# A change to a kernel

A Trainium2 kernel in raw Bass. Each change is traced through the code before it is run; then its result is given, and at the end why.

## The inputs

From the reference program:

~~~python
D_MODEL = 2048
BATCH = 1
SEQ = 256
DEPTH = 1
DEC_BATCH = 8
DEC_SEQ = 4
PAST_LEN = 2048
PAGE_SIZE = 128
D_MIX = D_MODEL
D_RG = D_MIX // 2
D_SC = D_MIX - D_RG
RG_HEADS = 16
RG_HEAD_DIM = D_RG // RG_HEADS
RG_CONV_W = 4
RG_C = 8.0
SC_GROUPS = 16
SC_CONV_W = 3
D_IN = 2 * D_RG + 3 * D_SC
N_MEM = 256
XA_HEADS = 4
XA_HEAD_DIM = D_MODEL // XA_HEADS
N_GROUPS = 4
EXPERTS_PER_GROUP = 4
N_EXPERTS = N_GROUPS * EXPERTS_PER_GROUP
TOP_K = 2
D_FF = D_MODEL // 4
EPS = 1e-6
kernel_name = "hymba_rglru_shortconv_memxattn_hmoe_step"
~~~

The reference program's inputs, by name, type and shape:

~~~text
x_prompt: float32 [1, 256, 2048]
x_sample: float32 [8, 4, 2048]
state_rglru_h: float32 [1, 8, 1024]
state_rglru_conv: float32 [1, 8, 3, 1024]
state_sconv: float32 [1, 8, 2, 1024]
cache_mem_k: float32 [1, 8, 256, 4, 512]
cache_mem_v: float32 [1, 8, 256, 4, 512]
mem_prompt: float32 [1, 256, 2048]
norm_mix: float32 [1, 2048]
w_in: float32 [1, 2048, 5120]
rg_conv_w: float32 [1, 4, 1024]
rg_conv_b: float32 [1, 1024]
rg_w_a: float32 [1, 16, 64, 64]
rg_b_a: float32 [1, 1024]
rg_w_x: float32 [1, 16, 64, 64]
rg_b_x: float32 [1, 1024]
rg_lambda: float32 [1, 1024]
sc_conv_w: float32 [1, 3, 1024]
norm_rg_out: float32 [1, 1024]
norm_sc_out: float32 [1, 1024]
w_out: float32 [1, 2048, 2048]
norm_xattn: float32 [1, 2048]
norm_mem: float32 [1, 2048]
xa_w_q: float32 [1, 2048, 2048]
xa_w_k: float32 [1, 2048, 2048]
xa_w_v: float32 [1, 2048, 2048]
xa_w_o: float32 [1, 2048, 2048]
norm_moe: float32 [1, 2048]
router_group_w: float32 [1, 2048, 4]
router_group_b: float32 [1, 4]
router_expert_w: float32 [1, 2048, 16]
router_expert_b: float32 [1, 16]
expert_w_gate: float32 [1, 16, 2048, 512]
expert_w_up: float32 [1, 16, 2048, 512]
expert_w_down: float32 [1, 16, 512, 2048]
norm_final: float32 [2048]
~~~

## The kernel

This version passes the check below. Parts that the changes do not touch are left out, as marked.

~~~python
import math
from contextlib import ExitStack
import numpy as np
import concourse.bass as bass
from concourse import mybir
ALU = mybir.AluOpType
ACT = mybir.ActivationFunctionType
AX = mybir.AxisListType
F32 = mybir.dt.float32
I32 = mybir.dt.int32
P = 128
D = 2048
DB = D // P
TP = 256
NB, ST = 8, 4
T = TP + NB * ST
RG = D // 2
# ... lines 18 to 20 left out
NH = 4
HB = DB // NH
NG, EG = 4, 4
NE = NG * EG
TOP_K = 2
# ... lines 26 to 33 left out
SLOTS = 8
TW = 512
KT = 4
C = 64
NJ = 2 * -(-((TOP_K * T + NE * (C - 1)) // C) // 2)
# ... lines 39 to 44 left out
    ROWS[_n] = _r
    _r += _c
# ... lines 47 to 53 stand in the diff
    TILE[_n] = _t
    _t += _c
UNIT, _u = {}, 0
for _n, _c in (("x", 3), ("mem", 2), ("pack", 1), ("x_stat", 1), ("mem_stat", 1), ("w_in", 8), ("gates", 2),
# ... lines 58 to 70 stand in the diff
    def __init__(self, sem):
        self.sem, self.n, self.i, self.per = sem, 0, None, 0
    def tick(self, ins, by=1):
        ins.then_inc(self.sem, by)
# ... lines 75 to 80 left out
        self.i, self.per, self.start = i, per, self.n
# ... lines 82 to 88 left out
def build(nc, a, o):
    ctx = ExitStack()
    with ctx:
        def sb(name, shape, dt=F32):
            return ctx.enter_context(nc.sbuf_tensor(name, shape, dt))
        def sem(name):
            return ctx.enter_context(nc.semaphore(name))
        ring = sb("ring", [P, SLOTS, KT * TW])
        xT = sb("xT", [P, DB, T])
        hT = sb("hT", [P, DB, T])
        mT = sb("mT", [P, DB, NM])
        kv_stage = sb("kv_stage", [P, 2, 2, TW])
        vec = sb("vec", [P, GB, NROWS])
        ident = sb("ident", [P, P])
        mean_d = sb("mean_d", [P, 32])
        mean_g = sb("mean_g", [P, 32])
        ones = sb("ones", [P, P])
        rstd = sb("rstd", [P, 2, T])
        small = sb("small", [P, 8, GB])
        consts = sb("consts", [P, 8])
        states = sb("states", [P, GB, NSTATE])
# ... lines 110 to 115 stand in the diff
        seq_mask = sb("seq_mask", [P, NB])
        loops = sb("loops", [1, 1], I32)
        A = sb("A", [P, 17100])
        def cut(at, *shape):
            n = math.prod(shape)
            v = A[:, at:at + n]
            if len(shape) == 2:
                v = v.rearrange("p (a b) -> p a b", b=shape[1])
            if len(shape) == 3:
                v = v.rearrange("p (a b c) -> p a b c", b=shape[1], c=shape[2])
            return v, at + n
        x_nat, at = cut(0, 3, D)
        mem_nat, at = cut(at, 2, D)
        pack, at = cut(at, RG)
        mem_sq, at = cut(at, DB, NM)
        rgx, at = cut(0, GB, XP)
        gelu, at = cut(at, GB, T)
        scb, at = cut(at, GB, T)
        usc, at = cut(at, GB, UP)
        xc, at = cut(at, GB, XO)
        HG = GB // 2
        gr, at = cut(at, HG, XO)
        gi, at = cut(at, HG, XO)
        ge, at = cut(at, HG, XO)
        gE, at = cut(at, HG, XO)
# ... lines 141 to 145 left out
        qT, at = cut(0, DB, T)
        kT, at = cut(at, DB, NM)
        pr, at = cut(at, 2 * NH, NM)
        pT, at = cut(at, 2, NH * TP)
        st, at = cut(at, 4, 2 * NH)
        o_nat, at = cut(at, TW)
        A_all, A = A, mT[:, :, :].rearrange("p a b -> p (a b)")
        lg, at = cut(0, 3, NG + NE)
        gt, at = cut(at, 3, 20 * 4)
        same_logit, at = cut(at, NG + NE)
        gate16, at = cut(at, 3, NE)
        mask16, at = cut(at, 3, NE)
# ... lines 158 to 166 stand in the diff
        silu, at = cut(at, TW)
        act_nat, at = cut(at, TW)
# ... lines 169 to 181 stand in the diff
        tile_used = sem("tile_used")
        unit_done = sem("unit_done")
        half_free = [sem("half0_free"), sem("half1_free")]
        x_loaded, mem_loaded, pack_loaded, wbd_loaded, wr_loaded = map(
            sem, ("x_loaded", "mem_loaded", "pack_loaded", "wbd_loaded", "wr_loaded"))
        consts_set, wbd_zeroed, wr_zeroed = map(sem, ("consts_set", "wbd_zeroed", "wr_zeroed"))
        partial_ready = sem("partial_ready")
        dve_step, pool_step = sem("dve_step"), sem("pool_step")
        squares_ready = sem("squares_ready")
        mem_sq_ready = sem("mem_sq_ready")
        h_ready = sem("h_ready")
# ... lines 193 to 195 left out
        clamp_ready, exp_ready, mult_in_ready, mult_ready, scanned = map(
            sem, ("clamp_ready", "exp_ready", "mult_in_ready", "mult_ready", "scanned"))
        kv_stored = [sem("kv_stored0"), sem("kv_stored1")]
        states_ready, states_stored = sem("states_ready"), sem("states_stored")
        max_ready, probs_scaled = sem("max_ready"), sem("probs_scaled")
# ... lines 201 to 206 stand in the diff
            return UNIT[("gates", "gates_b")[h]] + n
        def gain(name, b):
            return vec[:, b % GB, ROWS[name] + b // GB:ROWS[name] + b // GB + 1]
        def plus(n, i, per):
            return n if i is None else n + i * per
        def start_unit(pe, u, i=None, per=0):
            if u >= 2:
                pe.wait_ge(half_free[u % 2], plus(2 * (u // 2), i, per))
        def read_out(eng, u, i=None, per=0):
            eng.wait_ge(half_free[u % 2], plus(2 * (u // 2) + 2, i, per))
        def after_event(eng, e, i=None, per=0):
            eng.wait_ge(unit_done, plus(e + 1, i, per))
        def after_tile(eng, t, i=None, per=0):
            eng.wait_ge(tile_used, plus(t + 1, i, per))
        def bank(u, b):
            return ps[:, 4 * (u % 2) + b, :]
        def half(u, n=T, banks=4):
            return ps[:, 4 * (u % 2):4 * (u % 2) + banks, 0:n]
# ... lines 225 to 227 left out
            return x.rearrange("p (b k) n -> p b k n", k=4)
        def wait_tile(pe, t, i=None, per=8):
# ... lines 230 to 244 stand in the diff
        @block.sync
        def _(sp):
            sp.dma_start(x_nat[:, 0:2, :], a["x_prompt"][0].rearrange("(c p) d -> p c d", p=P)).then_inc(x_loaded, 16)
            sp.dma_start(x_nat[0:NB * ST, 2, :], a["x_sample"].rearrange("b t d -> (b t) d")).then_inc(x_loaded, 16)
            for name, rows in (("norm_mix", 2), ("norm_xattn", 2), ("norm_mem", 2), ("norm_moe", 2), ("rg_conv_w", CW),
# ... lines 250 to 252 left out
                src = a[name]
                if name == "norm_final":
                    src = src.rearrange("(r c) -> r c", c=RG)
                elif name.startswith("norm") and rows == 2:
                    src = src[0].rearrange("(r c) -> r c", c=RG)
# ... lines 258 to 273 left out
            def load_tile(t, dst, src, i=None, per=8):
                if t >= SLOTS:
                    v = t - SLOTS + 1
                    sp.wait_ge(tile_used, v if i is None else v + i * per)
                sp.dma_start(dst, src).then_inc(ring_loaded[t % SLOTS], 16)
# ... lines 279 to 310 left out
            sp.wait_ge(kv_stored[0], 16 * 4)
            sp.wait_ge(kv_stored[1], 16 * 4)
            prompt_tiles(t + 4 * NB - 4, 0)
# ... lines 314 to 341 stand in the diff
                    sp.dma_start(o["y_sample"].rearrange("b t d -> (b t) d"), y_nat[0:NB * ST, 2, :]
                                 ).then_inc(y_stored, 16)
            sp.wait_ge(y_stored, 16 * 3)
        @block.gpsimd
        def _(pool):
# ... lines 347 to 358 left out
            nc.gpsimd.affine_select(out=before[:, :], in_=ones[:, :], compare_op=ALU.is_gt, fill=0.0, base=0,
                                    pattern=[[1, P]], channel_multiplier=-1).then_inc(consts_set, 1)
            nc.gpsimd.iota(place_iota[:, :, :], pattern=[[0, 2], [1, C]], base=0, channel_multiplier=0,
                           allow_small_or_imprecise_dtypes=True).then_inc(consts_set, 1)
            nc.gpsimd.affine_select(out=seq_select[:, :], in_=ones[:, 0:NH * NB], compare_op=ALU.is_gt, fill=0.0, base=1,
                                    pattern=[[-ST, NH * NB]], channel_multiplier=1).then_inc(consts_set, 1)
# ... lines 365 to 370 stand in the diff
                    pool.dma_start(mem_out[n][:, :, g * TW:(g + 1) * TW], kv_stage[:, g % 2, :, :]
# ... lines 372 to 374 left out
            def out_rows(name, r0, n):
                dst = o[name][0]
                if len(dst.shape) == 3:
                    dst = dst.rearrange("b r c -> (b r) c")
# ... lines 379 to 387 left out
        def _(pe):
# ... lines 389 to 405 left out
            def stat(name, parts, squares, partial, i=None, per=0, groups=True):
                u = UNIT[name]
                start_unit(pe, u, i, per)
                for b, (w, sq, blocks, n) in enumerate(parts):
                    for k in blocks:
                        if groups and k % 4 == 0:
                            pe.wait_ge(squares, partial[0] + k // 4 + 1)
                        elif k == 0:
                            pe.wait_ge(squares, partial[0])
                        c = 32 * (k % 4)
                        m = mm(bank(u, b)[c:c + 32, 0:n], w[:, :], sq[:, k, :], start=(k < blocks[0] + 4),
                               stop=(k > blocks[-1] - 4))
                m.then_inc(unit_done, 1)
                pe.wait_ge(partial_ready, partial[1])
                for b, (w, sq, blocks, n) in enumerate(parts):
                    m = mm(bank(u, 2 + b)[:, 0:n], ones[:, :], rstd[:, partial[2] + b, 0:n], start=True, stop=True)
                m.then_inc(unit_done, 1)
# ... lines 423 to 565 left out
            m.then_inc(unit_done, 1)
            u = UNIT["logits"]
# ... lines 568 to 690 stand in the diff
                    m = nc.tensor.transpose(bank(u, b // 4)[0:rows, b % 4 * P:(b % 4 + 1) * P],
                                            hT[:, b, c * P:c * P + rows], ident[:, :])
                m.then_inc(unit_done, 1)
        @block.scalar
        def _(act):
            fn, copy = nc.scalar.activation, nc.scalar.copy
# ... lines 697 to 748 left out
            for n, name in enumerate(("w_k", "w_v")):
# ... lines 750 to 753 left out
                for g in range(4):
# ... lines 755 to 758 left out
                    copy(kv_stage[:, g % 2, :, :], half(u, TW, 2)).then_inc(half_free[u % 2], 2)
            u = UNIT["states"]
            after_event(act, EVENT["states"])
            act.wait_ge(kv_stored[0], 16 * 4)
# ... lines 763 to 771 stand in the diff
            for g in range(4):
                u = UNIT["w_q"] + g
                after_tile(act, TILE["w_q"] + 4 * g + 3)
                copy(qT[:, 4 * g:4 * g + 4, :], half(u)).then_inc(half_free[u % 2], 2)
# ... lines 776 to 793 left out
            for c in range(2):
                act.wait_ge(max_ready, NB + 1 + c)
                for h in range(NH):
                    n = NH * c + h
                    m = fn(pr[:, n, :], bank(u + c, h // 2)[:, h % 2 * NM:(h % 2 + 1) * NM], ACT.Exp,
                           bias=st[:, 1, n:n + 1], scale=SCALE, accum_out=st[:, 2, n:n + 1])
# ... lines 800 to 858 stand in the diff
                u = UNIT["y"] + c
                after_event(act, EVENT["y"] + c, n_loops, PE_EVENTS)
# ... lines 861 to 863 left out
        def _(dve):
            step = Count(dve_step)
            v = nc.vector
            tt, ts, stt = v.tensor_tensor, v.tensor_scalar, v.scalar_tensor_tensor
            def then(ins):
                step.tick(ins)
                dve.wait_ge(dve_step, step.value())
# ... lines 871 to 879 left out
            stt(out=small[:, 0, :], in0=lam, scalar=-1.0, in1=lam, op0=ALU.mult, op1=ALU.max).then_inc(lam_in, 1)
            def partial(name, count, banks, at=0, n=T, i=None):
                u = UNIT[name]
# ... lines 883 to 889 stand in the diff
                            op0=ALU.mult, op1=ALU.mult)
# ... lines 891 to 1097 left out
            def first_max(x, top, onehot, tmp):
                then(v.tensor_reduce(top, x, AX.X, ALU.max))
                then(tt(tmp, x, over(top, 4), ALU.is_equal))
                then(tt(tmp, tmp, w4.unsqueeze(1).broadcast_to([P, 3, 4]), ALU.mult))
# ... lines 1102 to 1119 stand in the diff
            tt(G(3), lg[:, :, 0:NG], over(G(0, 1), 4), ALU.subtract).then_inc(gate_in, 1)
            by_expert = gt[:, :, 4 * 5:4 * 9].rearrange("p c (g j) -> p c g j", g=NG)
# ... lines 1122 to 1131 left out
            tt(G(16, 1), G(13, 1), G(10, 1), ALU.subtract).then_inc(gate_in, 1)
            dve.wait_ge(gate_exp, 2)
            then(tt(G(2), G(11), G(14), ALU.add))
# ... lines 1135 to 1143 stand in the diff
            then(tt(G(11), G(11), over(G(18, 1), 4), ALU.mult))
            then(tt(G(18, 1), G(18, 1), G(17, 1), ALU.mult))
# ... lines 1146 to 1155 left out
                        op0=ALU.add, op1=ALU.mult)
            then(m)
# ... lines 1158 to 1184 stand in the diff
                for s in range(2):
                    if isinstance(p, int) and p == 0 and s == 0:
                        first = job_first[:, 0:1]
                        cols = lambda x: x[:, :, 0:1]
                    else:
                        g = p * 2 + s
                        e = dve.value_load(expert_of[0:1, bass.ds(g, 1)], min_val=0, max_val=NE - 1)
                        first = job_first[:, bass.ds(g, 1)]
                        cols = lambda x: x[:, :, bass.ds(e, 1)]
                    v.tensor_copy(job_gate[:, :, s:s + 1], cols(gate16))
                    then(ts(shifted[:, s, 0:3], cols(posm).rearrange("p c o -> p (c o)"), first, None, ALU.subtract))
# ... lines 1196 to 1245 stand in the diff
            step.leave_dynamic(n_loops)
            pair(n_loops, True)
            partial("final_stat", 6, 1, i=n_loops)
            apply_norm("norm_final", UNIT["final_stat"], xT, hT, range(DB), rstd[:, 0, :], T, h_ready, n_loops)
            for c in range(3):
                rows = P if c < 2 else NB * ST
# ... lines 1252 to 1280 left out
~~~

## The check

Each version is built for the chip and then run in the instruction-level simulator with its race detector on. The run must end, and the outputs must be finite and agree with the reference within bounds. A version can fail by a data race, a semaphore race, a deadlock, NaN or inf, wrong values, a read of memory that it has not written, or a refusal by the build. The simulator fills memory that was never written with NaN and refuses most reads of bytes that still belong to an earlier tile. The race detector takes semaphore waits and drains, with what follows from them, as order. Queue order serves between TensorE's matmuls and transposes, except in the row-tile case below; on another engine it does not order a compute instruction's write after an earlier compute instruction's read, whatever the distance. It also counts as data races, when nothing orders them, two engines on one PSUM bank and 32-partition quadrant, reads included; two matmuls from different row tiles of one tiling mode into one bank and quadrant; and two Pool instructions in which different Q7 cores both read or both write the same 16 partitions, the cores being counted from each operand's start partition. A wait on an engine's compute instruction covers its earlier compute instructions. Most reads of SBUF or PSUM bytes last written under another tensor's name are refused, padding included.

## Change 1, to the kernel above

~~~diff
--- before.py
+++ after.py
@@ -47,7 +47,8 @@
 NROWS = _r
 S_CONV, S_H, S_SC = 0, (1 + NB) * (CW - 1), (1 + NB) * CW
 NSTATE = S_SC + (1 + NB) * (SW - 1)
-PU, PE_EVENTS = 12, 9
+PE_EVENTS, MOE_SLOTS = 7, 12
+NX = NJ - NE
 TILE, _t = {}, 0
 for _n, _c in (("w_in", 32), ("w_last", 8), ("w_k", 16), ("w_v", 16), ("w_out", 16), ("w_q", 16), ("keys_0", 2),
                ("attention", 4 * NB), ("prompt_v", 2), ("w_o", 16), ("moe", 24)):
@@ -58,13 +59,13 @@
                ("w_last", 2), ("gates_b", 2),
                ("w_k", 4), ("mix_stat", 1), ("w_v", 4), ("states", 1), ("w_out", 4), ("xattn_stat", 1), ("w_q", 4),
                ("keys_0", 2), ("sample", 5 * NB), ("prompt", 7), ("w_o", 4), ("moe_stat", 1), ("router", 1), ("logits", 1), ("h_tok", 3),
-               ("places", 1), ("moe", 12), ("final_stat", 1), ("y", 3)):
+               ("places", 1), ("final_stat", 1), ("y", 3)):
     UNIT[_n] = _u
     _u += _c
 EVENT, _e = {}, 0
 for _n, _c in (("x", 3), ("mem", 2), ("pack", 1), ("x_stat", 2), ("mem_stat", 2), ("gates", 4), ("mix_stat", 2),
                ("states", 1), ("xattn_stat", 2), ("sample", 2 * NB), ("prompt", 6), ("moe_stat", 2), ("router", 1), ("logits", 1),
-               ("h_tok", 3), ("places", 1), ("moe", 9), ("final_stat", 2), ("y", 3)):
+               ("h_tok", 3), ("places", 1), ("pick_0", 1), ("moe", 7), ("final_stat", 2), ("y", 3)):
     EVENT[_n] = _e
     _e += _c
 class Count:
@@ -110,6 +111,7 @@
         wr = sb("wr", [P, DB, 32])
         rbias = sb("rbias", [P, NG + NE])
         before = sb("before", [P, P])
+        before_rep = sb("before_rep", [P, P])
         place_iota = sb("place_iota", [P, 2, C])
         expert_of = sb("expert_of", [1, NJ], I32)
         seq_select = sb("seq_select", [P, NH * NB])
@@ -158,9 +160,9 @@
         posm, at = cut(at, 3, NE)
         w4, at = cut(at, 4)
         tab, at = cut(at, 6, NE)
-        cmp, at = cut(at, NJ, NE)
-        jt, at = cut(at, 6, NJ)
-        job_first = jt[:, 5, :]
+        cmp, at = cut(at, NX, NE)
+        jt, at = cut(at, 5, NX)
+        job_first, at = cut(at, NJ)
         shifted, at = cut(at, 2, 4)
         job_gate, at = cut(at, 3, 2)
         place_gate, at = cut(at, 2)
@@ -169,13 +171,18 @@
         actT, at = cut(at, 2, KT, C)
         assert at <= DB * NM
         A = A_all
-        h_tok, at = cut(0, 3, D)
+        h_tok, at = cut(0, 2, D)
+        h_sam, at = cut(at, TW)
         pick, at = cut(at, 3, 2 * C)
         spread, at = cut(at, T)
-        x_pair, at = cut(at, D)
         xe, at = cut(at, DB, 2 * C)
         y_pair, at = cut(at, D)
+        more_slots, at = cut(at, 3, KT * TW)
+        assert at <= 17100
+        h_rep = xe
         y_nat = ring[:, 0:3, :]
+        moe_slots = [ring[:, (TILE["moe"] + n) % SLOTS, :] for n in range(SLOTS)] + [more_slots[:, n, :] for n in range(3)]
+        moe_slots.append(kv_stage[:, :, :, :].rearrange("p a b c -> p (a b c)"))
         states_nat = kv_stage[:, :, :, :].rearrange("p a b c -> p (a b c)")[:, 0:RG]
         ps = ctx.enter_context(nc.psum_tensor("ps", [P, 8, 512], F32))
         ring_loaded = [sem(f"ring_loaded{s}") for s in range(SLOTS)]
@@ -201,6 +208,10 @@
         gate_in, gate_exp, mask_ready, jobs_ready = map(sem, ("gate_in", "gate_exp", "mask_ready", "jobs_ready"))
         pick_ready, silu_ready = sem("pick_ready"), sem("silu_ready")
         y_stored = sem("y_stored")
+        moe_loaded = [sem(f"moe_loaded{n}") for n in range(MOE_SLOTS)]
+        h_rep_ready = sem("h_rep_ready")
+        place_out, act_out, product_out, pick_out, y_out, sum_out = map(
+            sem, ("place_out", "act_out", "product_out", "pick_out", "y_out", "sum_out"))
         def G(n, w=4):
             return gt[:, :, 4 * n:4 * n + w]
         def gates_unit(h, n):
@@ -230,15 +241,19 @@
             pe.wait_ge(ring_loaded[t % SLOTS], plus(16 * (t // SLOTS + 1), i, 16 * per // SLOTS))
         def tile_of(t):
             return ring[:, t % SLOTS, :].rearrange("p (k n) -> p k n", k=KT)
+        def moe_tile(m):
+            return moe_slots[m % MOE_SLOTS]
+        def wait_moe_tile(pe, m, i=None):
+            pe.wait_ge(moe_loaded[m % MOE_SLOTS], plus(16 * (m // MOE_SLOTS + 1), i, 32))
         def sample_cols(x, lead, per):
             return x.rearrange("p (b t) -> p b t", t=lead + ST)[:, :, lead + ST - per:]
         def tiles_of(w):
             return w.rearrange("(g k p) m -> g p k m", k=KT, p=P)
         w_in, w_out, w_q, w_k, w_v, w_o = (tiles_of(a[n][0]) for n in (
             "w_in", "w_out", "xa_w_q", "xa_w_k", "xa_w_v", "xa_w_o"))
-        e_gate = a["expert_w_gate"][0].rearrange("e (g k p) f -> e g p k f", k=KT, p=P)
-        e_up = a["expert_w_up"][0].rearrange("e (g k p) f -> e g p k f", k=KT, p=P)
-        e_down = a["expert_w_down"][0].rearrange("e (k p) m -> e p k m", p=P)
+        e_gate = a["expert_w_gate"][0].rearrange("e (p g k) f -> e g p k f", k=KT, p=P)
+        e_up = a["expert_w_up"][0].rearrange("e (p g k) f -> e g p k f", k=KT, p=P)
+        e_down = a["expert_w_down"][0].rearrange("e (k p) m -> e k p m", p=P)
         cache = [a[n][0].rearrange("b (c p) h d -> b c p (h d)", p=P) for n in ("cache_mem_k", "cache_mem_v")]
         mem_out = [o[n][0].rearrange("b (c p) h d -> p (b c) (h d)", p=P) for n in ("p_mem_k", "p_mem_v")]
         block = ctx.enter_context(nc.Block())
@@ -314,28 +329,38 @@
             cache_tiles(t + 4 * NB - 2, 1, NB - 1)
             prompt_tiles(TILE["prompt_v"], 1)
             load_matrix("w_o", w_o, 2)
-            def branch_tiles(e, t, i=None):
+            def moe_load(m, src, i=None):
+                if m >= MOE_SLOTS:
+                    sp.wait_ge(tile_used, plus(TILE["moe"] + m - MOE_SLOTS + 1, i, 24))
+                elif m < SLOTS:
+                    sp.wait_ge(tile_used, TILE["moe"] - SLOTS + m + 1)
+                else:
+                    sp.wait_ge(tile_used, TILE["w_o"])
+                sp.dma_start(moe_tile(m), src).then_inc(moe_loaded[m % MOE_SLOTS], 16)
+            def branch_tiles(e, m, tiles, i=None):
+                for j in tiles:
+                    src = (e_gate, e_up)[j % 2][bass.ds(e, 1), j // 2].rearrange("o p k f -> (o p) (k f)")
+                    moe_load(m + j, src, i)
+            def down_tiles(experts, m, i=None):
                 for j in range(8):
-                    src = (e_gate, e_up)[j % 2][bass.ds(e, 1), j // 2].rearrange("o p k f -> (o p) k f")
-                    load_tile(t + j, tile_of(t + j), src, i, per=24)
-            branch_tiles(0, TILE["moe"])
+                    moe_load(m + j, e_down[bass.ds(experts[j % 2], 1), j // 2].rearrange("o p m -> (o p) m"), i)
+            branch_tiles(0, 0, range(8))
+            branch_tiles(1, 8, range(4))
             sp.wait_ge(jobs_ready, 2)
-            def pair_of_jobs(i, last):
-                t = TILE["moe"] + 8
-                experts = [sp.value_load(expert_of[0:1, bass.ds(i * 2 + n, 1)], min_val=0, max_val=NE - 1)
-                           for n in range(2 if last else 3)]
-                branch_tiles(experts[1], t, i)
-                for j in range(8):
-                    src = e_down[bass.ds(experts[j % 2], 1), :, :, j // 2 * TW:(j // 2 + 1) * TW]
-                    load_tile(t + 8 + j, tile_of(t + 8 + j), src.rearrange("o p k f -> (o p) k f"), i, per=24)
-                if not last:
-                    branch_tiles(experts[2], t + 16, i)
+            def expert(g):
+                return sp.value_load(expert_of[0:1, bass.ds(g, 1)], min_val=0, max_val=NE - 1)
             n_loops = sp.value_load(loops[0:1, 0:1], min_val=NE // 2 - 1, max_val=NJ // 2 - 1)
             with sp.Fori(0, n_loops) as i:
-                pair_of_jobs(i, False)
-            pair_of_jobs(n_loops, True)
-            for c in range(3):
-                read_out(sp, UNIT["y"] + c, n_loops, PU)
+                experts = [expert(i * 2 + n) for n in range(4)]
+                branch_tiles(experts[1], 8, range(4, 8), i)
+                down_tiles(experts, 16, i)
+                branch_tiles(experts[2], 24, range(8), i)
+                branch_tiles(experts[3], 32, range(4), i)
+            experts = [expert(n_loops * 2 + n) for n in range(2)]
+            branch_tiles(experts[1], 8, range(4, 8), n_loops)
+            down_tiles(experts, 16, n_loops)
+            for c in range(3):
+                read_out(sp, UNIT["y"] + c)
                 if c < 2:
                     sp.dma_start(o["y_prompt"][0, c * P:(c + 1) * P, :], y_nat[:, c, :]).then_inc(y_stored, 16)
                 else:
@@ -365,6 +390,9 @@
             pool.wait_ge(consts_set, 9)
             nc.gpsimd.affine_select(out=seq_select[:, :], in_=seq_select[:, :], compare_op=ALU.is_gt, fill=0.0, base=ST,
                                     pattern=[[ST, NH * NB]], channel_multiplier=-1).then_inc(consts_set, 1)
+            nc.gpsimd.tensor_copy(before_rep[0:NB * ST, :].rearrange("p (r t) -> p r t", r=4),
+                                  before[0:NB * ST, 0:NB * ST].unsqueeze(1).broadcast_to([NB * ST, 4, NB * ST])
+                                  ).then_inc(consts_set, 1)
             for n, name in enumerate(("w_k", "w_v")):
                 for g in range(4):
                     read_out(pool, UNIT[name] + g)
@@ -568,123 +596,134 @@
             start_unit(pe, u)
             read_out(pe, u - 1)
             for c in range(3):
-                rows = P if c < 2 else NB * ST
-                m = mm(bank(u, c)[0:rows, 0:NG + NE], rstd[:, 0, c * P:c * P + rows], same_logit[:, :], start=True, stop=True)
+                own = rstd[:, 0, c * P:(c + 1) * P] if c < 2 else rstd[:, 1, 0:P]
+                m = mm(bank(u, c)[:, 0:NG + NE], own, same_logit[:, :], start=True, stop=True)
             m.then_inc(unit_done, 1)
             for c in range(3):
-                rows = P if c < 2 else NB * ST
                 u = UNIT["h_tok"] + c
                 start_unit(pe, u)
+                if c == 2:
+                    pe.wait_ge(h_rep_ready, 1)
                 for b in range(DB):
-                    m = nc.tensor.transpose(bank(u, b // 4)[0:rows, b % 4 * P:(b % 4 + 1) * P],
-                                            hT[:, b, c * P:c * P + rows], ident[:, :])
+                    own = hT[:, b, c * P:(c + 1) * P] if c < 2 else h_rep[:, b, :]
+                    m = nc.tensor.transpose(bank(u, b // 4)[:, b % 4 * P:(b % 4 + 1) * P], own, ident[:, :])
                 m.then_inc(unit_done, 1)
             u = UNIT["places"]
             start_unit(pe, u)
-            pe.wait_ge(consts_set, 10)
+            pe.wait_ge(consts_set, 11)
             pe.wait_ge(mask_ready, 1)
+            own_rows = (P, P, NB * ST)
             for c in range(3):
                 for k in range(c + 1):
-                    mm(bank(u, c)[:, 0:NE], before[:, :] if k == c else ones[:, :], mask16[:, k, :],
-                       start=(k == 0), stop=(k == c))
+                    n = own_rows[k]
+                    earlier = ones[0:n, :] if k < c else before[:, :] if c < 2 else before_rep[0:n, :]
+                    mm(bank(u, c)[:, 0:NE], earlier, mask16[0:n, k, :], start=(k == 0), stop=(k == c))
             for k in range(3):
-                m = mm(bank(u, 3)[:, 0:NE], ones[:, :], mask16[:, k, :], start=(k == 0), stop=(k == 2))
+                n = own_rows[k]
+                m = mm(bank(u, 3)[:, 0:NE], ones[0:n, :], mask16[0:n, k, :], start=(k == 0), stop=(k == 2))
             m.then_inc(unit_done, 1)
-            def pick_unit(u, i):
-                start_unit(pe, u, i, PU)
-                for b in range(4):
-                    for c in range(3):
-                        rows = P if c < 2 else NB * ST
-                        m = mm(bank(u, b), pick[0:rows, c, :], h_tok[0:rows, c, TW * b:TW * (b + 1)],
-                               start=(c == 0), stop=(c == 2))
+            def gather(blocks):
+                for b in blocks:
+                    for c in range(2):
+                        mm(ps[:, b // 4, b % 4 * P:(b % 4 + 1) * P], h_tok[:, c, b * P:(b + 1) * P], pick[:, c, :],
+                           start=(b % 4 == 0 and c == 0), stop=False, skip_group_check=True)
+            def gather_samples():
+                for j in range(4):
+                    for r in range(4):
+                        own = slice(32 * r, 32 * r + NB * ST)
+                        m = mm(ps[:, r, j * P:(j + 1) * P], h_sam[own, j * P:(j + 1) * P], pick[own, 2, :],
+                               start=False, stop=True, skip_group_check=True)
                 m.then_inc(unit_done, 1)
-            def place_unit(u, i):
-                start_unit(pe, u, i, PU)
-                for c in range(3):
-                    rows = P if c < 2 else NB * ST
-                    mm(bank(u, 0)[:, 0:2], pick[0:rows, c, :], job_gate[0:rows, c, :], start=(c == 0), stop=(c == 2))
-                for c in range(3):
-                    rows = P if c < 2 else NB * ST
-                    m = nc.tensor.transpose(bank(u, 1)[:, c * P:c * P + rows], pick[0:rows, c, :], ident[0:rows, 0:rows])
-                m.then_inc(unit_done, 1)
-            def turn_unit(u, picked, i):
-                start_unit(pe, u, i, PU)
-                read_out(pe, picked, i, PU)
-                for b in range(DB):
-                    m = nc.tensor.transpose(bank(u, b // 4)[:, b % 4 * P:(b % 4 + 1) * P], x_pair[:, b * P:(b + 1) * P],
-                                            ident[:, :])
-                m.then_inc(unit_done, 1)
-            def branch_unit(u, s, t, i):
-                start_unit(pe, u, i, PU)
+            ACT_BANK, BRANCH_BANK, GATE_BANK, SPREAD_BANK = 4, 5, 6, 7
+            def branch(s, t, i):
                 for g in range(4):
-                    wait_tile(pe, t + 2 * g, i, 24)
-                    wait_tile(pe, t + 2 * g + 1, i, 24)
+                    wait_moe_tile(pe, t + 2 * g, i)
+                    wait_moe_tile(pe, t + 2 * g + 1, i)
                     for k in range(KT):
                         b = KT * g + k
                         for n in range(2):
-                            m = mm(bank(u, 0)[C * n:C * n + C, :], xe[:, b, C * s:C * s + C], tile_of(t + 2 * g + n)[:, k, :],
+                            m = mm(ps[C * n:C * n + C, BRANCH_BANK, :], xe[:, b, C * s:C * s + C],
+                                   moe_tile(t + 2 * g + n).rearrange("p (k n) -> p k n", k=KT)[:, k, :],
                                    start=(b == 0), stop=(b == DB - 1))
                     m.then_inc(tile_used, 2)
-            def act_unit(u, branches, i):
-                start_unit(pe, u, i, PU)
-                read_out(pe, branches, i, PU)
+            def place():
+                for c in range(3):
+                    n = own_rows[c]
+                    mm(ps[:, GATE_BANK, 0:2], pick[0:n, c, :], job_gate[0:n, c, :], start=(c == 0), stop=(c == 2))
+                for c in range(3):
+                    n = own_rows[c]
+                    nc.tensor.transpose(ps[:, SPREAD_BANK, c * P:c * P + n], pick[0:n, c, :], ident[0:n, 0:n])
+            def turn_act():
                 for k in range(KT):
-                    m = mm(bank(u, 0)[:, k * C:(k + 1) * C], act_nat[0:C, k * P:(k + 1) * P], ident[0:C, 0:C],
+                    m = mm(ps[:, ACT_BANK, k * C:(k + 1) * C], act_nat[0:C, k * P:(k + 1) * P], ident[0:C, 0:C],
                            start=True, stop=True)
                 m.then_inc(unit_done, 1)
+            def scatter_bank(q):
+                return 4 * ((q + 1) % 2)
             def pair(i, last):
-                u, t = UNIT["moe"] + 4, TILE["moe"] + 8
-                uA1, uD, uS = (u + 2, u + 3, u + 4) if last else (u + 3, u + 4, u + 6)
-                act_unit(u, u - 2, i)
-                branch_unit(u + 1, 1, t, i)
+                place()
+                pe.wait_ge(product_out, plus(1, i, 2))
+                turn_act()
+                branch(1, 8, i)
                 if not last:
-                    pe.wait_ge(pick_ready, i + 2)
-                    pick_unit(u + 2, i)
-                act_unit(uA1, u + 1, i)
-                start_unit(pe, uD, i, PU)
-                read_out(pe, u, i, PU)
-                read_out(pe, uA1, i, PU)
-                for b in range(4):
-                    wait_tile(pe, t + 8 + 2 * b, i, 24)
-                    wait_tile(pe, t + 9 + 2 * b, i, 24)
-                    for k in range(KT):
+                    pe.wait_ge(pick_ready, plus(2, i, 1))
+                    pe.wait_ge(sum_out, plus(4, i, 4))
+                    gather(range(0, 6))
+                pe.wait_ge(product_out, plus(2, i, 2))
+                pe.wait_ge(act_out, plus(1, i, 2))
+                turn_act()
+                if not last:
+                    gather(range(6, 10))
+                pe.wait_ge(act_out, plus(2, i, 2))
+                pe.wait_ge(place_out, plus(1, i, 1))
+                for k in range(KT):
+                    for s in range(2):
+                        wait_moe_tile(pe, 16 + 2 * k + s, i)
+                    for b in range(4):
                         for s in range(2):
-                            m = mm(bank(uD, b)[C * s:C * s + C, :], actT[:, s, k, :], tile_of(t + 8 + 2 * b + s)[:, k, :],
-                                   start=(k == 0), stop=(k == KT - 1))
+                            m = mm(ps[C * s:C * s + C, 4 + b, :], actT[:, s, k, :],
+                                   moe_tile(16 + 2 * k + s)[:, b * TW:(b + 1) * TW], start=(k == 0), stop=(k == KT - 1))
                     m.then_inc(tile_used, 2)
                 if not last:
-                    turn_unit(u + 5, u + 2, i)
-                read_out(pe, uD, i, PU)
+                    gather(range(10, DB))
+                    gather_samples()
                 for q in range(4):
-                    start_unit(pe, uS + q, i, PU)
+                    if q == 0:
+                        pe.wait_ge(y_out, plus(2, i, 2))
+                    elif q == 1:
+                        if last:
+                            pe.wait_ge(sum_out, plus(4, i, 4))
+                        else:
+                            pe.wait_ge(pick_out, plus(4, i, 2))
+                    else:
+                        pe.wait_ge(sum_out, plus(4 + q - 1, i, 4))
                     for b in range(4):
                         j = 4 * q + b
-                        m = mm(bank(uS + q, b)[:, 0:T], y_pair[:, j * P:(j + 1) * P], spread[:, :], start=True, stop=True)
+                        m = mm(ps[:, scatter_bank(q) + b, 0:T], y_pair[:, j * P:(j + 1) * P], spread[:, :],
+                               start=True, stop=True)
                     m.then_inc(unit_done, 1)
                 if not last:
-                    read_out(pe, u + 5, i, PU)
-                    branch_unit(u + 10, 0, t + 16, i)
-                    place_unit(u + 11, i)
+                    pe.wait_ge(sum_out, plus(4 + 3, i, 4))
+                    branch(0, 24, i)
             for c in range(3):
                 read_out(pe, UNIT["h_tok"] + c)
+            read_out(pe, UNIT["places"])
             pe.wait_ge(jobs_ready, 2)
             n_loops = pe.value_load(loops[0:1, 0:1], min_val=NE // 2 - 1, max_val=NJ // 2 - 1)
             pe.wait_ge(pick_ready, 1)
-            u = UNIT["moe"]
-            pick_unit(u, None)
-            turn_unit(u + 1, u, None)
-            read_out(pe, u + 1)
-            branch_unit(u + 2, 0, TILE["moe"], None)
-            place_unit(u + 3, None)
-            read_out(pe, u + 3)
+            gather(range(DB))
+            gather_samples()
+            pe.wait_ge(pick_out, 2)
+            branch(0, 0, None)
             with pe.Fori(0, n_loops) as i:
                 pair(i, False)
             pair(n_loops, True)
-            stat("final_stat", [(mean_d, hT, range(DB), T)], squares_ready, (10, 6, 0), n_loops, PU)
+            pe.wait_ge(sum_out, plus(8, n_loops, 4))
+            stat("final_stat", [(mean_d, hT, range(DB), T)], squares_ready, (10, 6, 0))
             for c in range(3):
                 rows = P if c < 2 else NB * ST
                 u = UNIT["y"] + c
-                start_unit(pe, u, n_loops, PU)
+                start_unit(pe, u)
                 for b in range(DB):
                     if c == 0 and b % 4 == 0:
                         pe.wait_ge(h_ready, 4 * 4 + b // 4 + 1)
@@ -763,9 +802,9 @@
             act.wait_ge(kv_stored[1], 16 * 4)
             copy(states_nat[0:NSTATE, :].rearrange("p (a b) -> p a b", a=2), half(u, 512, 2)[0:NSTATE]
                  ).then_inc(half_free[u % 2], 2)
-            def squares(first, dst, i=None):
+            def squares(first, dst):
                 for g in range(4):
-                    read_out(act, first + g, i, PU)
+                    read_out(act, first + g)
                     fn(dst[:, 4 * g:4 * g + 4, :], xT[:, 4 * g:4 * g + 4, :], ACT.Square).then_inc(squares_ready, 1)
             squares(UNIT["w_out"], sq_res)
             root("xattn_stat", rstd[:, 0, :], bank(UNIT["xattn_stat"], 2)[:, 0:T])
@@ -800,59 +839,56 @@
                 m.then_inc(half_free[(u + c) % 2], 2)
             squares(UNIT["w_o"], sq_res)
             root("moe_stat", rstd[:, 0, :], bank(UNIT["moe_stat"], 2)[:, 0:T])
+            act.wait_ge(h_ready, 4 * 4)
+            copy(h_rep[:, :, :].rearrange("p b (r t) -> p b r t", r=4),
+                 hT[:, :, TP:T].unsqueeze(2).broadcast_to([P, DB, 4, NB * ST])).then_inc(h_rep_ready, 1)
             act.wait_ge(gate_in, 1)
             fn(G(4), G(3), ACT.Exp).then_inc(gate_exp, 1)
             act.wait_ge(gate_in, 2)
             fn(G(17, 1), G(16, 1), ACT.Exp).then_inc(gate_exp, 1)
             for c in range(3):
-                rows = P if c < 2 else NB * ST
                 u = UNIT["h_tok"] + c
                 after_event(act, EVENT["h_tok"] + c)
-                copy(h_tok[0:rows, c, :].rearrange("p (a b) -> p a b", a=4), half(u, 512)[0:rows]
-                     ).then_inc(half_free[u % 2], 2)
+                h = ps[:, 4 * (u % 2):4 * (u % 2) + 4, :].rearrange("p a b -> p (a b)").rearrange("p (q b) -> p b q", b=DB)
+                if c < 2:
+                    m = copy(h_tok[:, c, :].rearrange("p (b q) -> p b q", b=DB), h)
+                else:
+                    for r in range(4):
+                        own = slice(32 * r, 32 * r + NB * ST)
+                        m = copy(h_sam[own, :].rearrange("p (b q) -> p b q", b=4), h[own, 4 * r:4 * r + 4, :])
+                m.then_inc(half_free[u % 2], 2)
             act.wait_ge(jobs_ready, 2)
             n_loops = act.value_load(loops[0:1, 0:1], min_val=NE // 2 - 1, max_val=NJ // 2 - 1)
-            def halves(dst, u, banks):
-                b = banks[0]
-                return (dst.rearrange("p (a b) -> p a b", a=4)[:, b:b + 2, :],
-                        ps[:, 4 * (u % 2) + b:4 * (u % 2) + b + 2, :])
-            def picked(u, e, i):
+            def lower(dst, first):
+                return dst.rearrange("p (a b) -> p a b", a=4)[:, 0:2, :], ps[:, first:first + 2, :]
+            def picked(e, i):
                 after_event(act, e, i, PE_EVENTS)
-                copy(*halves(x_pair, u, (0, 1))).then_inc(half_free[u % 2], 1)
-            def turned(u, e, i):
-                after_event(act, e, i, PE_EVENTS)
-                copy(*halves(xe[:, :, :].rearrange("p b c -> p (b c)"), u, (0, 1))).then_inc(half_free[u % 2], 1)
-            def gate_branch(u, t, i):
-                after_tile(act, t + 7, i, 24)
-                fn(silu[0:C, :], bank(u, 0)[0:C, :], ACT.Silu).then_inc(silu_ready, 1)
-            def places(u, e, i):
+                copy(*lower(xe[:, :, :].rearrange("p b c -> p (b c)"), 0)).then_inc(pick_out, 1)
+            def gate_branch(t, i):
+                after_tile(act, TILE["moe"] + t + 7, i, 24)
+                fn(silu[0:C, :], ps[0:C, 5, :], ACT.Silu).then_inc(silu_ready, 1)
+            def pair(i, last):
+                e = EVENT["moe"]
                 after_event(act, e, i, PE_EVENTS)
                 for s in range(2):
-                    copy(place_gate[C * s:C * s + C, 0:1], bank(u, 0)[C * s:C * s + C, s:s + 1])
-                copy(spread[:, :], bank(u, 1)[:, 0:T]).then_inc(half_free[u % 2], 2)
-            def pair(i, last):
-                u, t, e = UNIT["moe"] + 4, TILE["moe"] + 8, EVENT["moe"] + 3
-                gate_branch(u + 1, t, i)
+                    copy(place_gate[C * s:C * s + C, 0:1], ps[C * s:C * s + C, 6, s:s + 1])
+                copy(spread[:, :], ps[:, 7, 0:T]).then_inc(place_out, 1)
+                gate_branch(8, i)
+                after_tile(act, TILE["moe"] + 16 + 7, i, 24)
+                act.wait_ge(place_out, plus(1, i, 1))
+                dst, src = lower(y_pair, 4)
+                fn(dst, src, ACT.Copy, scale=place_gate[:, 0:1]).then_inc(y_out, 1)
                 if not last:
-                    picked(u + 2, e + 1, i)
-                uD = u + (3 if last else 4)
-                after_tile(act, t + 15, i, 24)
-                dst, src = halves(y_pair, uD, (0, 1))
-                read_out(act, UNIT["moe"] + 3, i, PU)
-                fn(dst, src, ACT.Copy, scale=place_gate[:, 0:1]).then_inc(half_free[uD % 2], 1)
-                if not last:
-                    turned(u + 5, e + 3, i)
-                    gate_branch(u + 10, t + 16, i)
-                    places(u + 11, e + 8, i)
-            u, e = UNIT["moe"], EVENT["moe"]
-            picked(u, e, None)
-            turned(u + 1, e + 1, None)
-            gate_branch(u + 2, TILE["moe"], None)
-            places(u + 3, e + 2, None)
+                    picked(e + 2, i)
+                    gate_branch(24, i)
+            picked(EVENT["pick_0"], None)
+            gate_branch(0, None)
             with act.Fori(0, n_loops) as i:
                 pair(i, False)
             pair(n_loops, True)
-            squares(UNIT["final_stat"] - 4, hT, n_loops)
+            for g in range(4):
+                act.wait_ge(sum_out, plus(5 + g, n_loops, 4))
+                fn(hT[:, 4 * g:4 * g + 4, :], xT[:, 4 * g:4 * g + 4, :], ACT.Square).then_inc(squares_ready, 1)
             root("final_stat", rstd[:, 0, :], bank(UNIT["final_stat"], 2)[:, 0:T], n_loops)
             for c in range(3):
                 rows = P if c < 2 else NB * ST
@@ -883,7 +919,7 @@
                 after_event(dve, EVENT[name], i, PE_EVENTS)
                 v.tensor_copy(rstd[:, at:at + banks, 0:n], half(u, n, banks)).then_inc(partial_ready, 1)
             def apply_norm(name, u, src, dst, blocks, rs, n, ready=None, i=None):
-                read_out(dve, u, i, PU)
+                read_out(dve, u)
                 then(v.reciprocal(rs, rs))
                 for b in blocks:
                     m = stt(out=dst[:, b, 0:n], in0=src[:, b, 0:n], scalar=gain(name, b % (2 * GB)), in1=rs,
@@ -1102,18 +1138,20 @@
                 then(v.tensor_reduce(G(15, 1), tmp, AX.X, ALU.max))
                 then(tt(onehot, tmp, over(G(15, 1), 4), ALU.is_equal))
             for n in range(4):
-                v.memset(w4[:, n:n + 1], 4.0 - n)
-            then(v.memset(lg[:, :, :], 0.0))
+                m = v.memset(w4[:, n:n + 1], 4.0 - n)
+            then(m)
+            v.memset(job_first[:, 0:NE], 0.0)
             dve.wait_ge(wr_loaded, 16 * 4)
             then(v.tensor_reduce(same_logit, ident[:, :].rearrange("p (j e) -> p e j", j=4)[:, 0:NG + NE, :], AX.X, ALU.add))
             u = UNIT["router"]
             after_event(dve, EVENT["router"])
-            v.tensor_copy(rstd[:, 0, :], bank(u, 0)[:, 0:T]).then_inc(half_free[u % 2], 2)
+            v.tensor_copy(rstd[:, 1, 0:P].rearrange("p (r t) -> p r t", r=4),
+                          bank(u, 0)[:, TP:T].unsqueeze(1).broadcast_to([P, 4, NB * ST])).then_inc(half_free[u % 2], 1)
+            v.tensor_copy(rstd[:, 0, :], bank(u, 0)[:, 0:T]).then_inc(half_free[u % 2], 1)
             u = UNIT["logits"]
             after_event(dve, EVENT["logits"])
             for c in range(3):
-                rows = P if c < 2 else NB * ST
-                m = tt(lg[0:rows, c, :], bank(u, c)[0:rows, 0:NG + NE], rbias[0:rows, :], ALU.add)
+                m = tt(lg[:, c, :], bank(u, c)[:, 0:NG + NE], rbias[:, :], ALU.add)
             m.then_inc(half_free[u % 2], 2)
             read_out(dve, u)
             first_max(lg[:, :, 0:NG], G(0, 1), G(1), G(2))
@@ -1135,9 +1173,7 @@
             for c in range(3):
                 m = tt(mask16[:, c, :].rearrange("p (g j) -> p g j", g=NG), G(1)[:, c].unsqueeze(2).broadcast_to([P, NG, EG]),
                        G(2)[:, c].unsqueeze(1).broadcast_to([P, NG, EG]), ALU.mult)
-            then(m)
-            v.memset(mask16[NB * ST:64, 2, :], 0.0)
-            v.memset(mask16[64:P, 2, :], 0.0).then_inc(mask_ready, 1)
+            m.then_inc(mask_ready, 1)
             then(v.tensor_reduce(G(18, 1), G(4), AX.X, ALU.add))
             then(stt(out=G(18, 1), in0=G(17, 1), scalar=1.0, in1=G(18, 1), op0=ALU.add, op1=ALU.mult))
             then(v.reciprocal(G(18, 1), G(18, 1)))
@@ -1158,27 +1194,28 @@
             v.tensor_copy(tab[:, 0, :], bank(u, 3)[:, 0:NE]).then_inc(half_free[u % 2], 2)
             ts(posm[:, :, :], posm[:, :, :], -4.0 * NOWHERE, None, ALU.add)
             read_out(dve, u)
-            counts, jobs, ends, onesr = (tab[:, n, :] for n in range(4))
+            counts, extra, ends, onesr = (tab[:, n, :] for n in range(4))
             v.memset(onesr, 1.0)
-            then(ts(jobs, counts, float(C), 1.0, ALU.is_gt, ALU.add))
+            then(ts(extra, counts, float(C), None, ALU.is_gt))
             for n in range(2, -(-T // C)):
-                then(stt(out=jobs, in0=counts, scalar=float(C * n), in1=jobs, op0=ALU.is_gt, op1=ALU.add))
-            then(v.tensor_tensor_scan(ends, onesr, jobs, 0.0, ALU.mult, ALU.add))
+                then(stt(out=extra, in0=counts, scalar=float(C * n), in1=extra, op0=ALU.is_gt, op1=ALU.add))
+            then(v.tensor_tensor_scan(ends, onesr, extra, 0.0, ALU.mult, ALU.add))
             dve.wait_ge(consts_set, 10)
-            iota_g = place_iota[:, 0, 0:NJ]
-            over_e = ends.unsqueeze(1).broadcast_to([P, NJ, NE])
-            then(tt(cmp[:, :, :], over_e, iota_g.unsqueeze(2).broadcast_to([P, NJ, NE]), ALU.is_le))
+            iota_g = place_iota[:, 0, 0:NX]
+            then(ts(jt[:, 4, 0:NX // 2], iota_g[:, 0:NX // 2], 2.0, ends[:, NE - 1:NE], ALU.mult, ALU.is_lt))
+            then(v.tensor_reduce(jt[:, 3, 0:1], jt[:, 4, 0:NX // 2], AX.X, ALU.add))
+            ts(loops[0:1, 0:1], jt[0:1, 3, 0:1], float(NE // 2 - 1), None, ALU.add).then_inc(jobs_ready, 1)
+            over_e = ends.unsqueeze(1).broadcast_to([P, NX, NE])
+            then(tt(cmp[:, :, :], over_e, iota_g.unsqueeze(2).broadcast_to([P, NX, NE]), ALU.is_le))
             then(v.tensor_reduce(jt[:, 0, :], cmp[:, :, :], AX.X, ALU.add))
-            then(tt(cmp[:, :, :], cmp[:, :, :], jobs.unsqueeze(1).broadcast_to([P, NJ, NE]), ALU.mult))
+            then(tt(cmp[:, :, :], cmp[:, :, :], extra.unsqueeze(1).broadcast_to([P, NX, NE]), ALU.mult))
             then(v.tensor_reduce(jt[:, 1, :], cmp[:, :, :], AX.X, ALU.add))
-            then(tt(jt[:, 2, :], iota_g, jt[:, 1, :], ALU.subtract))
+            then(stt(out=jt[:, 2, :], in0=iota_g, scalar=1.0, in1=jt[:, 1, :], op0=ALU.add, op1=ALU.subtract))
             then(ts(jt[:, 3, :], jt[:, 0, :], float(NE), float(NOWHERE), ALU.is_ge, ALU.mult))
-            then(stt(out=job_first, in0=jt[:, 2, :], scalar=float(C), in1=jt[:, 3, :], op0=ALU.mult, op1=ALU.add))
+            then(stt(out=job_first[:, NE:NJ], in0=jt[:, 2, :], scalar=float(C), in1=jt[:, 3, :], op0=ALU.mult, op1=ALU.add))
             then(ts(jt[:, 0, :], jt[:, 0, :], float(NE - 1), None, ALU.min))
-            v.tensor_copy(expert_of[0:1, :], jt[0:1, 0, :]).then_inc(jobs_ready, 1)
-            then(ts(jt[:, 2, 0:NJ // 2], iota_g[:, 0:NJ // 2], 2.0, ends[:, NE - 1:NE], ALU.mult, ALU.is_lt))
-            then(v.tensor_reduce(jt[:, 4, 0:1], jt[:, 2, 1:NJ // 2], AX.X, ALU.add))
-            v.tensor_copy(loops[0:1, 0:1], jt[0:1, 4, 0:1]).then_inc(jobs_ready, 1)
+            v.tensor_copy(expert_of[0:1, 0:NE], place_iota[0:1, 0, 0:NE])
+            v.tensor_copy(expert_of[0:1, NE:NJ], jt[0:1, 0, :]).then_inc(jobs_ready, 1)
             dve.wait_ge(jobs_ready, 2)
             n_loops = dve.value_load(loops[0:1, 0:1], min_val=NE // 2 - 1, max_val=NJ // 2 - 1)
             def make_picks(p):
@@ -1196,50 +1233,42 @@
                     for c in range(3):
                         m = ts(pick[:, c, C * s:C * s + C], place_iota[:, 0, :], shifted[:, s, c:c + 1], None, ALU.is_equal)
                 m.then_inc(pick_ready, 1)
-            def upper(dst, u):
-                return dst.rearrange("p (a b) -> p a b", a=4)[:, 2:4, :], ps[:, 4 * (u % 2) + 2:4 * (u % 2) + 4, :]
-            def picked(u, e, i):
+            def upper(dst, first):
+                return dst.rearrange("p (a b) -> p a b", a=4)[:, 2:4, :], ps[:, first + 2:first + 4, :]
+            def picked(e, i):
                 after_event(dve, e, i, PE_EVENTS)
-                v.tensor_copy(*upper(x_pair, u)).then_inc(half_free[u % 2], 1)
-            def turned(u, e, i):
+                v.tensor_copy(*upper(xe[:, :, :].rearrange("p b c -> p (b c)"), 0)).then_inc(pick_out, 1)
+            def turned_act(s, e, i):
                 after_event(dve, e, i, PE_EVENTS)
-                v.tensor_copy(*upper(xe[:, :, :].rearrange("p b c -> p (b c)"), u)).then_inc(half_free[u % 2], 1)
-            def act_out(u, s, e, i):
-                after_event(dve, e, i, PE_EVENTS)
-                v.tensor_copy(actT[:, s, :, :].rearrange("p k c -> p (k c)"), bank(u, 0)[:, 0:KT * C]
-                              ).then_inc(half_free[u % 2], 2)
-            def product(u, t, n, i):
-                after_tile(dve, t + 7, i, 24)
+                v.tensor_copy(actT[:, s, :, :].rearrange("p k c -> p (k c)"), ps[:, 4, 0:KT * C]).then_inc(act_out, 1)
+            def product(t, n, i):
+                after_tile(dve, TILE["moe"] + t + 7, i, 24)
                 dve.wait_ge(silu_ready, plus(n, i, 2))
-                tt(act_nat[0:C, :], silu[0:C, :], bank(u, 0)[C:2 * C, :], ALU.mult).then_inc(half_free[u % 2], 2)
+                tt(act_nat[0:C, :], silu[0:C, :], ps[C:2 * C, 5, :], ALU.mult).then_inc(product_out, 1)
             def pair(i, last):
-                u, t, e = UNIT["moe"] + 4, TILE["moe"] + 8, EVENT["moe"] + 3
+                e = EVENT["moe"]
+                turned_act(0, e, i)
                 if not last:
-                    after_event(dve, e - 1, i, PE_EVENTS)
                     make_picks(i + 1)
-                act_out(u, 0, e, i)
-                product(u + 1, t, 2, i)
+                product(8, 2, i)
+                turned_act(1, e + 1, i)
+                after_tile(dve, TILE["moe"] + 16 + 7, i, 24)
+                dve.wait_ge(place_out, plus(1, i, 1))
+                dst, src = upper(y_pair, 4)
+                ts(dst, src, place_gate[:, 0:1], None, ALU.mult).then_inc(y_out, 1)
                 if not last:
-                    picked(u + 2, e + 1, i)
-                uA1, uD, uS, eA1, eS = (u + 2, u + 3, u + 4, e + 1, e + 2) if last else (u + 3, u + 4, u + 6, e + 2, e + 4)
-                act_out(uA1, 1, eA1, i)
-                after_tile(dve, t + 15, i, 24)
-                read_out(dve, UNIT["moe"] + 3, i, PU)
-                dst, src = upper(y_pair, uD)
-                ts(dst, src, place_gate[:, 0:1], None, ALU.mult).then_inc(half_free[uD % 2], 1)
-                if not last:
-                    turned(u + 5, e + 3, i)
+                    picked(e + 2, i)
+                eS = e + (2 if last else 3)
                 for q in range(4):
                     after_event(dve, eS + q, i, PE_EVENTS)
+                    first = 4 * ((q + 1) % 2)
                     x = xT[:, 4 * q:4 * q + 4, :]
-                    tt(x, x, half(uS + q), ALU.add).then_inc(half_free[(uS + q) % 2], 2)
+                    tt(x, x, ps[:, first:first + 4, 0:T], ALU.add).then_inc(sum_out, 1)
                 if not last:
-                    product(u + 10, t + 16, 3, i)
+                    product(24, 3, i)
             make_picks(0)
-            u, e = UNIT["moe"], EVENT["moe"]
-            picked(u, e, None)
-            turned(u + 1, e + 1, None)
-            product(u + 2, TILE["moe"], 1, None)
+            picked(EVENT["pick_0"], None)
+            product(0, 1, None)
             with dve.Fori(0, n_loops) as i:
                 step.enter(i, 2)
                 pair(i, False)
~~~

### Trace

1. The hunks, in order.
- Constants: `PE_EVENTS` 9 to 7, `MOE_SLOTS` 12, `NX = NJ - NE`; `UNIT` drops "moe"; `EVENT` gets `("pick_0", 1), ("moe", 7)`.
- SBUF: `before_rep`; `cmp`, `jt`, `job_first` recut in mT; in A, `h_tok` shrinks, `h_sam`, `more_slots` and `h_rep = xe` appear, `x_pair` goes; twelve `moe_slots`, the last in `kv_stage`.
- Semaphores: `moe_loaded`, `h_rep_ready`, `place_out`, `act_out`, `product_out`, `pick_out`, `y_out`, `sum_out`.
- Expert weight views: gate and up rows as `(p g k)`, down by `k`.
- SP: `moe_load`, new tile order. Pool: `before_rep` copy, `consts_set` 11.
- PE: logits, h_tok, places on replicated sample rows; gather, branch, place and scatter on fixed banks.
- ACT: `h_rep`, permuted `h_tok`, `pair` on the new semaphores. DVE: router copies, job tables, `pair`.

2. Job tables. T = 288, so NJ = 2 * ceil(24 / 2) = 24 and NX = 8. Can extra jobs exceed 8? An expert holds at most 288 tokens, giving 4 extras, and 576 assignments give at most 8 in all. `loops` = 7 + ceil(extras / 2), from 7 to 11, matching `min_val=NE // 2 - 1, max_val=NJ // 2 - 1`. The loop body therefore always runs at least seven times. The write of `jt[:, 3, :]` after the `loops` read has `then(tt(cmp...))` between, whose wait covers that read. This closes.

3. A-region space in floats: `h_tok` 4096, `h_sam` 4608, `pick` 4992, `spread` 5280, `xe` 7328, `y_pair` 9376, `more_slots` 15520, under the asserted 17100. `before_rep` adds 512 bytes per partition; the other tensors' total cannot be formed from what is printed.

4. Layout. `h_tok` is stored so that block b, column q is feature 16q + b. `gather` therefore puts x[16q + b] on partition q of block b, and `e (p g k) f` places weight row 16p + 4g + k on partition p. With b = 4g + k the contraction agrees. `h_sam` rows 32r hold blocks 4r to 4r+3, and `gather_samples` writes block 4r + j into bank r. Do row tiles share a bank? Each r writes only bank r, so no two 32-row tiles meet in one bank. This closes.

5. Replicated rows. `pick[own, 2, :]` needs sample positions on all four 32-row groups. `rstd[:, 1, 0:P]` repeats the sample columns, the logits take 128 rows, and `before_rep[0:n, :]` repeats the counting columns. `before_rep` rows 0 to 31 are written by Pool as increment 11, and PE waits for `consts_set` 11. The writer comes before the reader.

6. Slot 11. `moe_load(11, ...)` waits `tile_used` at `TILE["w_o"]` and writes `kv_stage`, which `states_nat` also views. Is the store of the states finished by then? `states_stored` has no wait among the printed SP lines; the store lines and their waits are left out. A possible race, left open. Where `sq_res` lies is also left out, so its distance from `more_slots` cannot be settled.

7. Prologue. `gather(range(DB))` and `gather_samples()` add one `unit_done`, index `EVENT["pick_0"]`. ACT and DVE each add 1 to `pick_out`, so PE passes `pick_out` 2. `branch(0, 0, None)` uses tiles 0 to 7 and adds 8 to `tile_used`. ACT raises `silu_ready` to 1, and DVE's `product(0, 1, None)` raises `product_out` to 1. `make_picks(0)` raised `pick_ready` to 1.

8. Pair i = 0 on PE. `place()` runs; `product_out` 1 is met; `turn_act()` raises `unit_done` to event e. DVE's `turned_act(0, ...)` raises `act_out` to 1, and `make_picks(1)` raises `pick_ready` to 2. `branch(1, 8, 0)` needs slots 8 to 11 (already requested) and tiles 12 to 15 (slots 0 to 3), whose loads wait for `TILE["moe"]` + 1 to + 4, all given by the first branch. PE passes it.

9. Next on PE: `pe.wait_ge(pick_ready, plus(2, i, 1))` is met, then `pe.wait_ge(sum_out, plus(4, i, 4))` asks for 4 at i = 0. Who has incremented `sum_out` by then? The semaphore is new in this diff, so no unchanged line can touch it. Its only increment is DVE's `tt(x, x, ps[:, first:first + 4, 0:T], ALU.add).then_inc(sum_out, 1)` inside `pair`. The prologue has none: `make_picks(0)`, `picked`, `product` raise other semaphores. The value at this wait is 0.

10. Can DVE reach those adds while PE waits? DVE completes `product(8, 2, 0)`, then `turned_act(1, e + 1, 0)` waits `unit_done` for the second `turn_act`, which stands after PE's blocked wait. The adds stand later still, behind `eS + q` events from the scatters, also after the blocked wait. ACT, after `gate_branch(8, 0)`, waits for down tiles that PE has not used. SP continues only until a slot must be freed by `tile_used`. No engine can move PE on: a closed cycle.

11. Is the offset of 4 intended for some other count? The rest shares it: `sum_out` at q = 2 asks 4 + 1 + 4i, where the first add of pair i gives 4i + 1; the final wait `plus(8, n_loops, 4)` asks 4n + 8 where n + 1 pairs give 4n + 4; ACT's final squares ask 4n + 5 + g. All assume four increments before the loop, and none is printed in the prologue. Even in the last pair, q = 1 asks 4n + 4 while only 4n + 1 adds could have happened.

12. The event table, independently. A middle trip makes two `turn_act`, one `gather_samples` and four scatters: 7, matching `PE_EVENTS`. The last pair makes 2 + 4 = 6, as DVE's `eS = e + (2 if last else 3)` says. With M events before the loop, the first final_stat event brings the count to M + 7n + 7. `partial("final_stat", ...)` waits `EVENT["final_stat"] + 1 + 7n` = M + 7n + 8. PE gives its next event only after `partial_ready` 6, which that wait holds back. The old table was consistent by the same sum: prologue 3 plus last pair 6 was 9. A second deadlock stands here, later than the first.

13. Other waits: `place_out`, `act_out`, `product_out`, `y_out` and `pick_out` agree by count (`pick_out` 2 in the prologue, then 2 per pair, with `plus(4, i, 2)` after the pair's own copies).

14. Weighing. The cycle on `sum_out` in the first trip is certain on every schedule, since `n_loops` is at least 7. The final_stat count is a second certain stall behind it. The `kv_stage` reuse is a possible data race that would come earlier but rests on unseen lines. The forecast is a run that stops with PE waiting for `sum_out` 4.

Verdict before the run: it deadlocks (chance of passing: 4 in 100).

### Result

The version failed with a data race.

~~~text
RaceCondition: Single-core race (core 0)
WRITE(kv_stage) without proper synchronization with prior op READ(kv_stage) that updates states_stored to 16, but this WRITE only waited on states_stored >= 0. Both are SDMA packets (numbered per (queue, engine) ring, over the whole run, in the order their producers registered them): prior is packets on SWDGE queue 0 (qPoolDynamic) engines 0,1,2 (#8 on engine 0); current is packets on HWDGE queue of SP (qSPDynamicHW) engines 0,1,2,3,4,5,6,7,8,9,10,11,12,13,14,15 (#194 on engine 0): different DMA queues, and nothing but a waited semaphore orders packets across queues. Remedy: wait the earlier D [cut]
Prior Instruction I-1050 :  PL DMACopy wait:S[half1_free]>=32 out=[dt.float32@out_p_conv_set:[[1024, 3], [1, 1024]]] in=[dt.float32@kv_stage_set:[[2048, 3], [1, 1024]]] queue=qPoolDynamic mode=Copy oob_is_err=True cce_op=AluOpType.bypass single_packet=False ant_dge_precooked=False  update:S[states_stored]+=16
Current Instruction I-645 :  SP DMACopy wait:S[tile_used]>=140 out=[dt.float32@kv_stage_set:[[2048, 128], [1, 2048]]] in=[dt.float32@in_expert_w_up_set+1050624:[[8192, 128], [1, 2048]]] queue=qSPDynamicHW mode=Copy oob_is_err=True cce_op=AluOpType.bypass single_packet=False ant_dge_precooked=True  update:S[moe_loaded11]+=16
~~~

## Trying a fix

Step 6 left this race open: I-645 fills slot 11 after `tile_used` 140 only, while I-1050 may still read `kv_stage`. SP must await every state store, likely six, `states_stored` 96. Steps 9 to 12 name two stalls behind it: four missing `sum_out` counts, and "moe" one event too long.

~~~diff
--- before.py
+++ after.py
@@ -66,5 +66,5 @@
 for _n, _c in (("x", 3), ("mem", 2), ("pack", 1), ("x_stat", 2), ("mem_stat", 2), ("gates", 4), ("mix_stat", 2),
                ("states", 1), ("xattn_stat", 2), ("sample", 2 * NB), ("prompt", 6), ("moe_stat", 2), ("router", 1), ("logits", 1),
-               ("h_tok", 3), ("places", 1), ("pick_0", 1), ("moe", 7), ("final_stat", 2), ("y", 3)):
+               ("h_tok", 3), ("places", 1), ("pick_0", 1), ("moe", 6), ("final_stat", 2), ("y", 3)):
     EVENT[_n] = _e
     _e += _c
@@ -337,4 +337,5 @@
                 else:
                     sp.wait_ge(tile_used, TILE["w_o"])
+                    sp.wait_ge(states_stored, 16 * 6)
                 sp.dma_start(moe_tile(m), src).then_inc(moe_loaded[m % MOE_SLOTS], 16)
             def branch_tiles(e, m, tiles, i=None):
@@ -1215,5 +1216,5 @@
             then(stt(out=job_first[:, NE:NJ], in0=jt[:, 2, :], scalar=float(C), in1=jt[:, 3, :], op0=ALU.mult, op1=ALU.add))
             then(ts(jt[:, 0, :], jt[:, 0, :], float(NE - 1), None, ALU.min))
-            v.tensor_copy(expert_of[0:1, 0:NE], place_iota[0:1, 0, 0:NE])
+            v.tensor_copy(expert_of[0:1, 0:NE], place_iota[0:1, 0, 0:NE]).then_inc(sum_out, 4)
             v.tensor_copy(expert_of[0:1, NE:NJ], jt[0:1, 0, :]).then_inc(jobs_ready, 1)
             dve.wait_ge(jobs_ready, 2)
~~~

The new wait puts the state stores before slot 11's first load. Four counts before the loop make every `sum_out` wait agree with the adds, and six last-pair events let `final_stat` start at M + 7n + 7. The store count of six is likely but unseen: too many deadlocks, too few races again. An overlap of `sq_res` with `more_slots` may still show. Passing is somewhat more likely than not. Chance of passing: 60 in 100.

The patched version passed the check.

The pass bears out the guess of six stores, made without the store lines, which are left out: a count too high would block SP, and one too low would leave a race to report. The race is cured, but the wait also holds back slots 8 to 10, which lie in `more_slots`; their loads can no longer run beside the state stores, and a wait for m = 11 alone would do. The `sum_out` and "moe" hunks were not tested alone, and the patched version was not run on a chip.

## Why change 1 failed

Only a waited semaphore orders DMAs of different queues: the Trainium skill's DMA page says that nothing orders DMAs across the 16 engines and that the completion semaphore is the author's only order. Before the change the expert tiles used only `ring`, so no printed SP load wrote over the states. A chip could store weights as state, though the long gap makes this unlikely (not run).

The trace in hindsight. Step 6 named the reuse of `kv_stage` but left it open, and step 14 ranked it under the deadlock while saying that it "would come earlier"; its forecast of a stop at `sum_out` 4, and the verdict with it, were false. The guard was printed: it is a PE counter, which by itself does not prove that a Pool DMA has finished. A wait in the left-out lines stayed possible.

The deadlocks of steps 9 to 12 recount correctly, though no run shows them, since both stalls come after the load that the detector objected to. The patched version has neither. Four counts on the `expert_of` copy meet the first `sum_out` wait; banks 0 to 3 are safe there because PE has already passed `pe.wait_ge(pick_out, 2)`. With `("moe", 6)` the final_stat wait asks for the M + 7n + 7 that PE gives.

To carry over. When a buffer becomes the target of a new DMA load, check that the load is ordered after the completion of every DMA outside its own ring (one queue of one DMA engine) that may still read the buffer; an engine's progress counter stands in for that only if what it counts is itself ordered after the completion of those DMAs. A possible race that is met earlier can be reported before a certain deadlock later.
